# A change to a kernel

A Trainium2 kernel in raw Bass. Each change is traced through the code before it is run; then its result is given, and at the end why.

## The inputs

From the reference program:

~~~python
D_MODEL = 1024
BATCH = 1
SEQ = 1024
DEPTH = 1
GRID_W = 64
CTX_LEN = 256
RET_HEADS = 4
RET_DV = D_MODEL // (2 * RET_HEADS)
RET_DK = RET_DV // 2
HG_HEADS = 4
HG_DV = D_MODEL // (2 * HG_HEADS)
HG_DK = HG_DV
RET_QK_W = RET_HEADS * RET_DK
RET_V_W = RET_HEADS * RET_DV
HG_K_W = HG_HEADS * HG_DK
HG_V_W = HG_HEADS * HG_DV
PROJ_WIDTHS = (RET_QK_W, RET_QK_W, RET_V_W, RET_V_W, HG_K_W, HG_K_W, HG_K_W, HG_V_W, HG_V_W)
PROJ_W = sum(PROJ_WIDTHS)
CHUNK = 64
ROPE_BASE = 10000.0
EPS = 1e-6
N_EXPERTS = 32
TOP_K = 4
D_FF = D_MODEL
SWIGLU_LIMIT = 7.0
SWIGLU_ALPHA = 1.702
MOE_BLOCK = 128
kernel_name = "hybrid_retention_hgrn2_moe_dit"
_drawn_inputs = setup_inputs
def setup_inputs(seed: int = 0) -> dict:
    key = jax.random.key(seed)
    ks = jax.random.split(key, 20)
    f32 = jnp.float32
    sd = D_MODEL ** -0.5
    nrm = lambda k, s: jax.random.normal(k, s, f32)
    return {
        "x": nrm(ks[0], (BATCH, SEQ, D_MODEL)),
        "c": nrm(ks[1], (BATCH, D_MODEL)),
        "ctx": nrm(ks[2], (BATCH, CTX_LEN, D_MODEL)),
        "c_ctx": nrm(ks[3], (D_MODEL,)),
        "w_ada": nrm(ks[4], (DEPTH, D_MODEL, 6 * D_MODEL)) * sd,
        "b_ada": nrm(ks[5], (DEPTH, 6 * D_MODEL)) * 0.02,
        "norm_mix_w": 1.0 + 0.02 * nrm(ks[6], (DEPTH, D_MODEL)),
        "norm_ffn_w": 1.0 + 0.02 * nrm(ks[7], (DEPTH, D_MODEL)),
        "w_in": nrm(ks[8], (DEPTH, D_MODEL, PROJ_W)) * sd,
        "w_out": nrm(ks[9], (DEPTH, D_MODEL, D_MODEL)) * sd,
        "hg_lb": nrm(ks[10], (DEPTH + 1, 2, HG_K_W)) * 0.5,
        "hg_norm_w": 1.0 + 0.02 * nrm(ks[11], (DEPTH, HG_DV)),
        "router_w": nrm(ks[12], (DEPTH, D_MODEL, N_EXPERTS)) * sd,
        "router_b": nrm(ks[13], (DEPTH, N_EXPERTS)) * 0.01,
        "w1": nrm(ks[14], (DEPTH, N_EXPERTS, D_MODEL, 2 * D_FF)) * sd,
        "b1": nrm(ks[15], (DEPTH, N_EXPERTS, 2 * D_FF)) * 0.02,
        "w2": nrm(ks[16], (DEPTH, N_EXPERTS, D_FF, D_MODEL)) * (D_FF ** -0.5),
        "b2": nrm(ks[17], (DEPTH, N_EXPERTS, D_MODEL)) * 0.02,
        "norm_final_w": 1.0 + 0.02 * nrm(ks[18], (D_MODEL,)),
    }
def setup_inputs(seed=0):
    import zlib
    import numpy as np
    out = dict(_drawn_inputs(seed))
    spreads = {}
    factors = {'hg_lb': 2.714,
     'hg_norm_w': 2.982,
     'router_b': 2.855,
     'b1': 6.587,
     'b2': 8.0,
     'norm_final_w': 2.874}
    for name, (base, spread) in spreads.items():
        noise = np.random.default_rng([zlib.crc32(name.encode()), seed]).standard_normal(out[name].shape)
        drawn = base * np.exp(spread * noise) if base else spread * noise
        out[name] = jnp.asarray(drawn.astype(out[name].dtype))
    for name, factor in factors.items():
        out[name] = (out[name] * factor).astype(out[name].dtype)
    return out
~~~

## The kernel

This version passes the check below. Parts that the changes do not touch are left out, as marked.

~~~python
from contextlib import ExitStack
from itertools import accumulate
import math
import numpy as np
import concourse.bass as bass
from concourse import mybir
F32 = mybir.dt.float32
F32R = mybir.dt.float32r
U32 = mybir.dt.uint32
I32 = mybir.dt.int32
ALU = mybir.AluOpType
ACT = mybir.ActivationFunctionType
AX = mybir.AxisListType
P = 128
D = 1024
KT = D // P
CTX, SEQ = 256, 1024
CT, LT = CTX // P, SEQ // P
NT = CT + LT
# ... lines 20 to 24 left out
NE = 32
TOPK = 4
EPS = 1e-6
CAP = 256
LIMIT = 7.0
GLU_MAX = LIMIT / (1.0 + math.exp(-1.702 * LIMIT))
PARTS = SEQ // CAP
UNITS = NE + TOPK * SEQ // CAP
SLOTS = 4
WSLOT = 2048
# ... lines 35 to 40 left out
def constants():
    p = np.arange(P)
    f = np.float32
    out = {"ident": np.eye(P, dtype=f)}
# ... lines 45 to 73 left out
    e, part = np.arange(NE)[:, None], CAP * np.arange(PARTS)[None]
    out["unit_ids"] = np.concatenate([0 * e + np.arange(UNITS)[None], e, 0 * e + part, e * SEQ + part], 1).astype(f)
# ... lines 76 to 78 left out
class Steps:
    def __init__(self, engine, sem, base=0):
        self.engine, self.sem, self.base, self.n = engine, sem, base, 0
    def did(self, ins):
        self.n += 1
        ins.then_inc(self.sem, 1)
        return self.n
    def wait(self, n=None):
        self.engine.wait_ge(self.sem, self.base + (self.n if n is None else n))
    def link(self, ins):
        self.did(ins)
        self.wait()
class Machine:
    def __init__(self, nc, ctx):
        self.nc, self.ctx, self.sem_ctx, self.sems = nc, ctx, ctx, []
    def sb(self, name, shape, dt=F32):
        return self.ctx.enter_context(self.nc.sbuf_tensor(name, shape, dt))
# ... lines 96 to 99 left out
    def ps(self, name, shape=(P, 512), dt=F32):
        return self.ctx.enter_context(self.nc.psum_tensor(name, list(shape), dt))
    def sem(self, name):
        self.sems.append(self.sem_ctx.enter_context(self.nc.semaphore(name)))
        return self.sems[-1]
    def stage(self, keep):
        self.sem_ctx, self.sems, self.stale = ExitStack(), [], keep["stale"].sems
        old = keep["stale"]
        keep["stale"] = self
        self.ctx.callback(old.sem_ctx.close)
        return self
    def clear_stale(self, g):
        for x in self.stale:
            g.sem_clear(x)
def modulate(nc, m, dram, keep):
    with ExitStack() as ctx:
        t = Machine(nc, ctx).stage(keep)
        TURNS = 3
        xt = t.sb("xt", [P, NT, D])
        wa = [t.sb(f"wa{k}", [P, WSLOT]) for k in range(KT)]
        rows = t.sb("rows", [48, P])
        cols = t.sb("cols", [P, 48])
        scs = t.sb("scs", [P, 2, KT])
        square = t.sb("square", [P, D])
        ms = t.sb("ms", [P, NT])
        rstd = t.sb("rstd", [P, NT])
# ... lines 126 to 137 stand in the diff
        eps_set = t.sem("eps_set")
        squared = t.sem("squared")
        root_ready = t.sem("root_ready")
        normed = t.sem("normed")
        turned = t.sem("turned")
        evacuated = t.sem("evacuated")
        cols_turned = t.sem("cols_turned")
        cols_ready = t.sem("cols_ready")
# ... lines 146 to 159 stand in the diff
        @block.sync
        def _(sp):
            sp.dma_start(ident[:], dram["ident"]).then_inc(keep["const_in"], 16)
            sp.dma_start(rows[0:16, :], dram["b_ada"][0, 0:2 * D].rearrange("(r p) -> r p", p=P)).then_inc(c_in, 16)
            sp.dma_start(rows[16:24, :], dram["norm_mix_w"][0].rearrange("(r p) -> r p", p=P)).then_inc(c_in, 16)
            sp.dma_start(rows[24:40, :], dram["hg_lb"].rearrange("a b (r p) -> (a b r) p", p=P)).then_inc(c_in, 16)
            sp.dma_start(sc[:, 0, :], dram["c"][0].rearrange("(p k) -> p k", k=KT)).then_inc(c_in, 16)
            sp.dma_start(sc[:, 1, :], dram["c_ctx"].rearrange("(p k) -> p k", k=KT)).then_inc(c_in, 16)
            w = dram["w_ada"][0].rearrange("(p k) n -> p k n", k=KT)
            def load_x(i):
                src = dram["ctx"][0] if i < CT else dram["x"][0]
                r = i if i < CT else i - CT
                sp.dma_start(xt[:, i, :], src[r * P:(r + 1) * P, :]).then_inc(x_in[i], 16)
            for k in range(KT):
                sp.dma_start(wa[k][:], w[:, k, 0:WSLOT]).then_inc(w_ada_in[k], 16)
                for i in range(2 * k, min(2 * k + 2, NT)):
                    load_x(i)
            for half in range(2):
                load_value_weights(sp, dram, keep, half)
# ... lines 179 to 183 left out
        def _(act):
            def evacuate(i):
                for b in range(2):
                    n = 2 * i + b
                    act.wait_ge(turned, n + 1)
                    act.activation(uT[:, 4 * b:4 * b + 4, i * P:(i + 1) * P], tp[n % TURNS][:].rearrange("p (k t) -> p k t", k=4), ACT.Copy).then_inc(evacuated, 1)
            act.wait_ge(c_in, 80)
            act.activation(scs[:], sc[:], ACT.Sigmoid).then_inc(silu_part, 1)
            act.wait_ge(lb_part, 1)
            act.activation(lb[:], lbd[:], ACT.Sigmoid).then_inc(keep["lb_ready"], 1)
            act.wait_ge(eps_set, 1)
            for i in range(NT):
                act.wait_ge(x_in[i], 16)
                if i:
                    act.wait_ge(squared, i)
                act.activation(square[:], xt[:, i, :], ACT.Square, accum_out=ms[:, i:i + 1]).then_inc(squared, 1)
                act.wait_ge(squared, i + 1)
                act.activation(rstd[:, i:i + 1], ms[:, i:i + 1], ACT.Sqrt, scale=1.0 / D, bias=eps[:]).then_inc(root_ready, 1)
                if i >= 2:
# ... lines 203 to 255 stand in the diff
        def _(pe):
            pe.wait_ge(keep["const_in"], 16)
            pe.wait_ge(c_in, 80)
# ... lines 259 to 266 stand in the diff
                for b in range(2):
                    n = 2 * i + b
                    if n >= TURNS:
                        pe.wait_ge(evacuated, n - TURNS + 1)
# ... lines 271 to 277 stand in the diff
                    mm.then_inc(rows_done, 1)
# ... lines 279 to 294 stand in the diff
    at = h * P + (O_ZF, O_ZB, O_HQ)[i]
    sp.dma_start(keep["h_W"][n % 2], dram["w_in"][0].rearrange("(k p) n -> p k n", p=P)[:, :, at:at + P]).then_inc(keep["h_w_in"][n % 2], 16)
def load_value_weights(sp, dram, keep, half):
    w = dram["w_in"][0].rearrange("(k p) n -> p k n", p=P)[:, half * (KT // 2):(half + 1) * (KT // 2), O_HV:O_HV + 512]
    sp.dma_start(keep["slots"][2 + half][:].rearrange("p (k n) -> p k n", k=KT // 2), w).then_inc(keep["hv_w_in"][half], 16)
def hgrn2(nc, m, dram, keep):
    with ExitStack() as ctx:
        t = Machine(nc, ctx).stage(keep)
        HT = LT // 2
        HALF_TILE = LEVELS[0]
        HN = HT * P
        NL = len(LEVELS)
        DIFF = 8 * (NL - 1)
        NF, FB = len(FINE), 2 * FINE[0]
        KH = KT // 2
        GROUPS, PAIR = 8, 2 * P
        EARLY_FIRST = 2
        FIRST_ROWS = 4
        row_of = lambda x: NT - EARLY + (x + EARLY - 4) % EARLY
        slots, slots_r, uT, ulo, uhi, ident = keep["slots"], keep["slots_r"], keep["uT"], keep["uT_r"], keep["uhi"], keep["ident"]
# ... lines 315 to 325 left out
        assert B_at + 12 * HN + 4 * HT * STEP <= keep["rqk_at"] + 4 * NT * HEADS * P
# ... lines 327 to 329 left out
        ktok0 = t.sb("h_ktok", [P, NT, P])
# ... lines 331 to 349 left out
        val = t.sb("h_val", [P, NT, P])
        total = t.sb("h_total", [P, 2, NT])
# ... lines 352 to 373 left out
        pj = [t.ps(f"h_pj{i}") for i in range(2)]
        ps = [t.ps(f"h_ps{i}") for i in range(4)]
        po = t.ps("h_po")
        tb = [t.ps("h_tb"), po]
        ups = ps + tb
# ... lines 379 to 381 left out
        picked st_ready o_done squared mean_ready root_ready o_ready early_high early_low rows_done rows_taken""".split()
        S = {x: t.sem("h_" + x) for x in names}
# ... lines 384 to 393 left out
        def values_out(e):
            for i in range(4):
                e.wait_ge(v_out[i], 16 * ((NT - i + 3) // 4))
# ... lines 397 to 414 left out
        def ahead_pieces(h):
            return tuple((x[:].rearrange("p (i n) -> p i n", n=STEP), part) for x, part in ((aheadA, slice(0, AN)), (aheadB[h % 2], slice(AN, N))))
# ... lines 417 to 427 left out
        def gate_bank(x):
            return ps[x % 4] if x < LT else pj[x % 2]
# ... lines 430 to 432 left out
        def _(sp):
# ... lines 434 to 470 left out
            sp.dma_start(nw[:], dram["hg_norm_w"].to_broadcast((P, P))).then_inc(S["const_in"], 16)
# ... lines 472 to 474 left out
            for x in range(FIRST_ROWS, NT - 2):
                store_values(x)
            load_gate_weights(0)
            for x in range(NT - 2, NT):
# ... lines 479 to 506 left out
        def _(pe):
            def values(x, which):
                tok = slice(x * P, (x + 1) * P)
                out = ps[x % 4]
# ... lines 511 to 544 left out
            def output_gates(x):
# ... lines 546 to 548 left out
                elif x < 4:
                    pe.wait_ge(S["v_copied"], NT)
# ... lines 551 to 562 left out
            def early_rows(x):
                if x < 2:
                    pe.wait_ge(S["q_ready"], 2 * HEADS - 1 + x)
                else:
                    pe.wait_ge(S["rows_taken"], x - 1)
# ... lines 568 to 576 left out
                mm.then_inc(S["rows_done"], 1)
            def turn_keys(h, n):
# ... lines 579 to 585 left out
                for i in range(min(4, NT - 4 * g)):
                    c = 4 * g + i
                    tt = pe.transpose(tb[n % 2][:, i * P:(i + 1) * P], kdec[d][:, c * P:(c + 1) * P], ident[:])
                tt.then_inc(S["turned"], 1)
            def updates(h):
# ... lines 591 to 594 left out
                for n in range(6):
                    d, g = divmod(n, 3)
                    pe.wait_ge(S["ktok_ready"], 6 * h + n + 1)
                    for i in range(min(4, NT - 4 * g)):
# ... lines 599 to 601 left out
            def scores(h, j):
                half, i = divmod(j, HT)
                out = ps[j % 4]
# ... lines 605 to 640 left out
            def keep_warm(bank, n):
                for _ in range(n):
                    pe.matmul(bank[:, 0:P], ident[:], ident[:], start=True, stop=True)
            keep_warm(ps[3], 14)
# ... lines 645 to 652 left out
            for x in range(FIRST_ROWS, NT - 2):
# ... lines 654 to 656 left out
            for x in range(NT - 2, NT):
# ... lines 658 to 668 left out
            for h in range(HEADS):
# ... lines 670 to 696 left out
                if more:
                    for n in range(6):
                        turn_keys(h + 1, n)
                        if n in (0, 3):
                            keep_warm(ps[0], 10 if n == 0 else 5)
# ... lines 702 to 710 left out
                else:
                    keep_warm(ps[0], 16)
        @block.scalar
        def _(act):
            def high_rows(x):
# ... lines 716 to 718 left out
                act.activation(uhi[:, :, tok], uT[:, :, tok], ACT.Copy).then_inc(S["u_high"], 1)
            def high_values(half):
                act.wait_ge(keep["hv_w_in"][half], 16)
                act.activation(vhi[half][:], slots[2 + half][:], ACT.Copy).then_inc(S["vw_high"], 1)
            def high_chunk(n):
                act.wait_ge(w_in[n % 2], 16 * (n // 2 + 1))
                act.activation(Whi[n % 2], W[n % 2], ACT.Copy).then_inc(S["cw_high"], 1)
            def high_gates(pair):
                act.wait_ge(gw_in[pair], 16)
                act.activation(g_hi[pair][:], g_raw[pair][:], ACT.Copy).then_inc(S["gw_high"], 1)
            def high_early(half):
                act.wait_ge(keep["p_w_in"][half], 16)
                act.wait_ge(S["u_done"], 6 * HEADS)
                act.activation(early_hi[half][:], slots[half][:], ACT.Copy).then_inc(S["early_high"], 1)
            def value(x):
# ... lines 734 to 736 left out
                act.activation(vout[x % 4][:], ps[x % 4][:], ACT.Copy).then_inc(S["v_copied"], 1)
            def output_gate(x):
# ... lines 739 to 741 left out
                act.activation(gout[x % 2][:], gate_bank(x)[:, 0:PAIR], ACT.Copy).then_inc(S["g_copied"], 1)
            def copy_z(h, i):
# ... lines 744 to 751 left out
                act.activation(to, pj[i % 2][:, 0:z - a], ACT.Copy).then_inc(S["z_copied"], 1)
            def logs(h):
# ... lines 754 to 761 left out
                for d in range(2):
                    act.wait_ge(S["z_sig"], 4 * h + 2 * d + 2)
                    for (x, _), (to, _), (ahead, _) in zip(key_pieces(h, d), cum_pieces(h), ahead_pieces(h)):
                        act.activation(ahead[:, :, 1:STEP] if d else to, tiles(x) if d else x, ACT.Ln, scale=bound[:, h, d, 1:2], bias=bound[:, h, d, 0:1]).then_inc(S["logf"], 1)
            def key_decays(h):
                act.wait_ge(S["cumulated"], 6 * h + 3)
                act.wait_ge(S["u_done"], 6 * h)
                for x, part in cum_pieces(h):
                    for i, to in enumerate(range(part.start, part.stop, P)):
                        k = act.activation(kdec[0][:, to:to + P], tiles(x)[:, i], ACT.Exp, scale=-1.0, bias=tiles(x)[:, i, P - 1:P])
# ... lines 772 to 774 left out
                for x, part in ahead_pieces(h):
                    act.activation(tiles(kdec[1][:, part]), x[:, :, 0:P], ACT.Exp).then_inc(S["exped"], 1)
            def query_decays(h):
# ... lines 778 to 780 left out
                for half in range(2):
                    x = ahead_pieces(h)[half][0] if half else ahead_pieces(h)[half][0][:, CT:]
                    for i in range(HT):
                        k = act.activation(tiles(qdec[1])[:, half * HT + i], x[:, i, 0:P], ACT.Exp, scale=-1.0, bias=x[:, i, P:STEP])
                k.then_inc(S["exped"], 1)
            def totals(h):
                for x, part in cum_pieces(h):
                    act.activation(total[:, 0, part.start // P:part.stop // P], tiles(x)[:, :, P - 1], ACT.Exp).then_inc(S["totals"], 1)
                for x, part in ahead_pieces(h):
                    act.activation(total[:, 1, part.start // P:part.stop // P], x[:, :, P], ACT.Exp).then_inc(S["totals"], 1)
            def query_sig(h, j):
# ... lines 792 to 794 left out
                else:
                    act.wait_ge(S["v_done"], NT)
                act.activation(q[:, j * 512:(j + 1) * 512], pj[j][:], ACT.Tanh, scale=0.5).then_inc(S["q_sig"], 1)
            def turned_keys(h, n):
                d, g = divmod(n, 3)
                m_ = min(4, NT - 4 * g)
                act.wait_ge(S["turned"], 6 * h + max(3, n + 1) if d else 6 * h + n + 1)
                act.wait_ge(S["u_done"], 6 * h)
                act.activation(ktok[d][:, 4 * g:4 * g + m_, :], tb[n % 2][:, 0:m_ * P].rearrange("p (i n) -> p i n", i=m_), ACT.Copy).then_inc(S["ktok_ready"], 1)
            def gate_sig(h):
# ... lines 805 to 810 left out
                act.activation(gate_tanh(h), gate_tanh(h), ACT.Copy, scale=0.5, bias=0.5).then_inc(S["g_sig"], 1)
            def early_rows(x):
                act.wait_ge(S["rows_done"], x + 1)
# ... lines 814 to 817 left out
                if row_of(x) < NT - 4:
                    act.wait_ge(S["lev_ready"], 2 * HEADS - 1)
                    act.wait_ge(S["lev_sub"], DIFF * (HEADS - 1) + DIFF // 2)
                act.activation(keep["rqk"][:, row_of(x), :], pj[x % 2][:], ACT.Copy).then_inc(S["rows_taken"], 1)
            def first_level(h, half):
                act.wait_ge(S["s_done"], LT * h + half * HT)
                act.wait_ge(S["middles"], 4 * (h + 1))
                if h == 0 and half == 0:
                    act.wait_ge(S["v_done"], NT)
# ... lines 827 to 830 left out
                for i in range(HT):
                    mf, mb = fwd[:, i, 0, HALF_TILE - 1:HALF_TILE], bwd[:, i, 1, 0:1]
                    act.activation(k4[:, i, 0], fwd[:, i, 0], ACT.Exp, scale=-1.0, bias=mf)
                    k = act.activation(k4[:, i, 1], bwd[:, i, 1], ACT.Exp, bias=middle[:, h % 2, 1, half * HT + i:half * HT + i + 1])
                k.then_inc(S["lev_exp"], 1)
                for i in range(HT):
                    mf, mb = fwd[:, i, 0, HALF_TILE - 1:HALF_TILE], bwd[:, i, 1, 0:1]
                    act.activation(q4[:, i, 0], bwd[:, i, 0], ACT.Exp, scale=-1.0, bias=mb)
                    k = act.activation(q4[:, i, 1], fwd[:, i, 1], ACT.Exp, bias=middle[:, h % 2, 0, half * HT + i:half * HT + i + 1])
# ... lines 840 to 944 left out
        def _(g):
            def levels(h, half, which):
                g.wait_ge(S["s_done"], LT * h + half * HT)
                if h == 0 and half == 0:
                    g.wait_ge(S["v_done"], NT)
                    values_out(g)
                for l in which:
# ... lines 952 to 956 left out
                    mf = fwd[:, :, :, 0, hl - 1:hl].to_broadcast((P, HT, nb, hl))
                    mb = bwd[:, :, :, 1, 0:1].to_broadcast((P, HT, nb, hl))
# ... lines 959 to 961 left out
            def gates(h):
# ... lines 963 to 965 left out
                g.tensor_tensor(gate, gate, nw[:].unsqueeze(1).to_broadcast((P, LT, P)), ALU.mult).then_inc(S["gate_ready"], 1)
# ... lines 967 to 989 left out
        def _(v):
            c = Steps(v, S["dve"])
            def modulated(j):
                a, z = RNG[j]
                b = 1 if j == 0 else 0
                for k in range(KT):
                    v.tensor_scalar(uT[:, k, a:z], uT[:, k, a:z], keep["acol"][:, k, b:b + 1], keep["bcol"][:, k, b:b + 1], ALU.mult, ALU.add).then_inc(keep["u_ready"], 1)
# ... lines 997 to 1040 left out
            def decayed_keys(h, d):
# ... lines 1042 to 1044 left out
                for x, part in key_pieces(h, d):
                    v.tensor_tensor(kdec[d][:, part], kdec[d][:, part], x, ALU.mult).then_inc(S["dec_ready"], 1)
# ... lines 1047 to 1050 left out
            def level(h, half, l):
# ... lines 1052 to 1054 left out
                if l == 0:
                    v.wait_ge(S["s_done"], LT * h + half * HT)
                    if h == 0 and half == 0:
                        v.wait_ge(S["v_done"], NT)
# ... lines 1059 to 1065 left out
            def states(h, d):
# ... lines 1067 to 1072 left out
                U = lambda i: ups[3 * d + i // 4][:, (i % 4) * P:(i % 4 + 1) * P]
                x, a = state[d], total[:, d, :]
                s.link(v.tensor_copy(x[:, LT, :], U(d)))
                first, order = (0, range(LT - 1)) if d == 0 else (LT - 1, range(LT - 1, 0, -1))
                s.link(v.scalar_tensor_tensor(x[:, first, :], x[:, LT, :], a[:, 1 - d:2 - d], U(1 - d), ALU.mult, ALU.add))
                for j in order:
                    to = j + 1 if d == 0 else j - 1
                    s.link(v.scalar_tensor_tensor(x[:, to, :], x[:, j, :], a[:, CT + j:CT + j + 1], U(CT + j), ALU.mult, ALU.add))
                assert s.n == LT + 1
            def pick(h, j):
# ... lines 1083 to 1088 left out
                v.tensor_tensor(st[j % 2][:], ps[j % 4][:, 0:P], far[:], ALU.mult).then_inc(S["picked"], 1)
                v.tensor_tensor(picked[:], ps[j % 4][:, P:P + NF * FB].rearrange("p (r n) -> p r n", r=NF), masks[:], ALU.mult).then_inc(S["picked"], 1)
# ... lines 1091 to 1109 left out
            for x in range(6, NT):
# ... lines 1111 to 1114 left out
            for n, (src, sign) in enumerate([(keep["lb"], 1.0), (keep["oml"], 1.0), (keep["oml"], -1.0)]):
                v.tensor_scalar(bound[:, :, :, n], src[:].rearrange("p (d h) -> p h d", d=2), sign, None, ALU.mult).then_inc(S["bounds"], 1)
# ... lines 1117 to 1183 left out
def project_retention(nc, m, dram, keep):
    with ExitStack() as ctx:
# ... lines 1186 to 1197 left out
        pb = [t.ps(f"p_pb{i}") for i in range(4)]
        prow = t.ps("p_row")
        names = "w_high w_low done taken zeroed row_set ada_added row_summed row_ready row_out b_in trig_in g_sig turned_part turned".split()
        S = {x: t.sem("p_" + x) for x in names}
        w_in = keep["p_w_in"]
        JOBS = [(keep["rqk"], 0, NT - EARLY), (keep["rv"], 0, NT), (keep["rg"], CT, NT)]
        BASE = [0, NT - EARLY, 2 * NT - EARLY, 2 * NT - EARLY + LT]
        sc = keep["silu"]
# ... lines 1206 to 1213 left out
        def _(sp):
            wa = dram["w_ada"][0].rearrange("(p k) n -> p k n", k=KT)
            def load_ada(n):
# ... lines 1217 to 1219 left out
                sp.dma_start(land[n % LANDS], wa[:, k, (2 + c) * D:(3 + c) * D]).then_inc(ada_in[n % LANDS], 16)
# ... lines 1221 to 1243 left out
        def _(pe):
            def keep_warm(n):
                for _ in range(n):
                    pe.matmul(prow[:, 0:P], keep["ident"][:], keep["ident"][:], start=True, stop=True)
            for n, (_, first, end) in enumerate(JOBS):
                for i in range(first, end):
                    x = BASE[n] + i - first
                    if n == 1 and i == 6:
                        pe.wait_ge(S["row_set"], 1)
# ... lines 1253 to 1271 left out
        def _(act):
            def high(n, half):
                i = (2 * n + half) % SLOTS
                act.wait_ge(w_in[i], 16 * ((2 * n + half) // SLOTS + 1))
                act.activation(whi[i][:], slots[i][:], ACT.Copy).then_inc(S["w_high"], 1)
            for n, (to, first, end) in enumerate(JOBS):
                if n == 2:
                    act.wait_ge(S["row_summed"], 1)
                for i in range(first, end):
# ... lines 1281 to 1286 left out
                    if n < 2:
                        act.activation(to[:, i - first, :], pb[x % 4][:], ACT.Copy).then_inc(S["taken"], 1)
# ... lines 1289 to 1291 left out
        def _(v):
# ... lines 1293 to 1296 left out
            def add_ada(n):
# ... lines 1298 to 1300 left out
                if k == 0:
                    v.tensor_scalar(a, land[n % LANDS], sc[:, 0, k:k + 1], None, ALU.mult).then_inc(S["ada_added"], 1)
                else:
                    v.wait_ge(S["ada_added"], n - 3)
                    v.scalar_tensor_tensor(a, land[n % LANDS], sc[:, 0, k:k + 1], a, ALU.mult, ALU.add).then_inc(S["ada_added"], 1)
            v.memset(row_of[:], 0.0).then_inc(S["zeroed"], 1)
            v.wait_ge(S["zeroed"], 1)
            v.memset(row_of[:].rearrange("p j r -> p (j r)")[:, 0:KT * KT:KT + 1], 1.0).then_inc(S["row_set"], 1)
            added = 0
            for i in range(1, NT):
# ... lines 1311 to 1322 left out
            def rotate(i):
# ... lines 1324 to 1328 left out
                cb, sb = (z[:, i, :].unsqueeze(1).to_broadcast((P, 2 * HEADS, HALF)) for z in (cos, sin))
# ... lines 1330 to 1346 left out
def retention(nc, m, dram, keep):
    with ExitStack() as ctx:
        t = Machine(nc, ctx).stage(keep)
        rv, rqk, gate = keep["rv"], keep["rqk"], keep["rg"]
        kd = [t.sb(f"r_kd{i}", [P, NT, P]) for i in range(2)]
# ... lines 1352 to 1361 left out
        tb = [t.ps(f"r_tb{i}") for i in range(2)]
        pu = [t.ps(f"r_pu{i}") for i in range(3)]
        ps = t.ps("r_ps")
        po = [t.ps(f"r_po{i}") for i in range(2)]
        names = """rows_in power_set dve kd_ready qk_turned qT_ready kT_ready qdT_ready
        u_done states_ready s_done st_ready o_done squared mean_ready root_ready o_ready""".split()
        S = {x: t.sem("r_" + x) for x in names}
        o = keep["ret_o"]
        ident = keep["ident"]
        both = lambda h: rqk[:, CT:, h * P:(h + 1) * P]
# ... lines 1372 to 1380 left out
        def _(pe):
            def turn_qk(h):
                for g in range(2):
                    pe.wait_ge(S["qT_ready"], 2 * max(0, h - 1) + (g + 1 if h else 0))
                    pe.wait_ge(S["kT_ready"], 2 * max(0, h - 1) + (g + 1 if h else 0))
                    for i in range(4):
                        tt = pe.transpose(tb[g][:, i * P:(i + 1) * P], rqk[:, CT + 4 * g + i, h * P:(h + 1) * P], ident[:])
                    tt.then_inc(S["qk_turned"], 1)
# ... lines 1389 to 1396 left out
            def scores(h, g):
# ... lines 1398 to 1401 left out
                for i in range(4):
                    mm = pe.matmul(ps[:, i * P:(i + 1) * P], kT[h % 2][:, 4 * g + i, :], qT[h % 2][:, 4 * g + i, :], start=True, stop=True)
# ... lines 1404 to 1415 left out
            def keep_warm(bank, n):
                for _ in range(n):
                    pe.matmul(bank[:, 0:P], ident[:], ident[:], start=True, stop=True)
# ... lines 1419 to 1436 left out
        def _(g):
            def decayed_queries(h, k):
# ... lines 1439 to 1442 left out
                for b in range(2):
                    g.wait_ge(S["qdT_ready"], 4 * h + 2 * k + b)
                    row = rows[:, b, h].unsqueeze(1).to_broadcast((RDK, 4, P))
# ... lines 1446 to 1468 left out
        def _(act):
            def decayed_keys(h):
                if h >= 2:
                    act.wait_ge(S["u_done"], 3 * (h - 1))
                for b in range(2):
                    d = dcol[:, h, 2 + b:3 + b]
                    act.activation(kd[h % 2][:, 0:CT, b * RDK:(b + 1) * RDK], rqk[:, 0:CT, (HEADS + h) * RDK:(HEADS + h + 1) * RDK], ACT.Copy, scale=d)
                    x = act.activation(kd[h % 2][:, CT:, b * RDK:(b + 1) * RDK], both(h)[:, :, RDK:], ACT.Copy, scale=d)
                x.then_inc(S["kd_ready"], 1)
            def turned_qk(h):
                for g in range(2):
# ... lines 1480 to 1483 left out
                    act.activation(qT[h % 2][:, 4 * g:4 * g + 4, :], tb[g][0:RDK, :].rearrange("p (i n) -> p i n", i=4), ACT.Copy).then_inc(S["qT_ready"], 1)
                    act.activation(kT[h % 2][:, 4 * g:4 * g + 4, :], tb[g][RDK:, :].rearrange("p (i n) -> p i n", i=4), ACT.Copy).then_inc(S["kT_ready"], 1)
# ... lines 1486 to 1509 left out
        def _(v):
            c = Steps(v, S["dve"])
            def states(h):
# ... lines 1513 to 1516 left out
                U = lambda b, i: pu[i // 4][b * RDK:(b + 1) * RDK, (i % 4) * P:(i % 4 + 1) * P]
# ... lines 1518 to 1529 left out
            def masked(h, g):
# ... lines 1531 to 1533 left out
                v.tensor_tensor(st[h % 2][:, 4 * g:4 * g + 4, :], ps[:].rearrange("p (i n) -> p i n", i=4), decay[:, h].unsqueeze(1).to_broadcast((P, 4, P)), ALU.mult).then_inc(S["st_ready"], 1)
# ... lines 1535 to 1549 left out
def route(nc, m, dram, keep):
    with ExitStack() as ctx:
# ... lines 1552 to 1558 left out
        earlier = t.sb("o_earlier", [P, P])
# ... lines 1560 to 1571 left out
        part = t.sb("o_part", [P, D])
# ... lines 1573 to 1604 left out
        py = [t.ps(f"o_py{j}", [P, 2, 512]) for j in range(2)]
# ... lines 1606 to 1617 left out
        S = {n: t.sem("o_" + n) for n in names}
# ... lines 1619 to 1621 left out
        ident = keep["ident"]
# ... lines 1623 to 1625 left out
        yo, bias = keep["yo"], keep["bias"]
# ... lines 1627 to 1630 left out
        def _(sp):
# ... lines 1632 to 1635 left out
            for n, dst in enumerate((g1, shift, scale)):
                sp.dma_start(dst[:], dram["ada_rows"][:, n * D:(n + 1) * D].to_broadcast((P, D))).then_inc(S["const_in"], 16)
            sp.dma_start(fw[:], dram["norm_ffn_w"].to_broadcast((P, D))).then_inc(S["const_in"], 16)
# ... lines 1639 to 1641 left out
            sp.dma_start(rb[:], dram["router_b"].to_broadcast((P, NE))).then_inc(S["const_in"], 16)
# ... lines 1643 to 1651 left out
            sp.dma_start(g2rows[:], dram["ada_rows"][:, 3 * D:].to_broadcast((P, D))).then_inc(S["b2_in"], 16)
            sp.wait_ge(S["zeroed"], 1)
# ... lines 1654 to 1681 left out
        def _(pe):
            def turn_merged(i):
# ... lines 1684 to 1687 left out
                for n in range(2):
                    for k in range(4):
                        src = keep["ret_o"][:, k, i, :] if n == 0 else keep["hg_o"][:, i, k * P:(k + 1) * P]
                        tt = pe.transpose(tb[n][:, k * P:(k + 1) * P], src, ident[:])
                    tt.then_inc(S["m_turned"], 1)
# ... lines 1693 to 1727 left out
            def logits(i):
                pe.wait_ge(S["v_ready"], i + 1)
                pe.wait_ge(S["mlo_ready"], 2 * min(LT, i + 3))
                for n in range(2):
                    for k in range(4):
                        tt = pe.transpose(tb[n][:, k * P:(k + 1) * P], vv[i % 2][:, (4 * n + k) * P:(4 * n + k + 1) * P], ident[:])
                    tt.then_inc(S["v_turned"], 1)
# ... lines 1735 to 1753 left out
            def turn_gates(i):
                pe.wait_ge(S["gates_ready"], i + 1)
                pe.wait_ge(S["sum_ready"], min(i, LT - 3))
                pe.transpose(pg(i), gates4[i % 2][:].rearrange("p g e -> p (g e)"), ident[:]).then_inc(S["gates_turned"], 1)
# ... lines 1758 to 1823 left out
            for i in range(4):
                tt = pe.transpose(tb[0][:, i * P:(i + 1) * P], b1rows[:, i, :], ident[:])
            tt.then_inc(S["b1_turned"], 1)
# ... lines 1827 to 1829 left out
        def _(act):
            def high_rows(i):
                for n in range(2):
                    act.wait_ge(S["m_turned"], 2 * i + n + 1)
                    act.activation(mhi[i % 2][:, 4 * n:4 * n + 4, :], tb[n][:].rearrange("p (k n) -> p k n", k=4), ACT.Copy).then_inc(S["mhi_ready"], 1)
            def root(i):
# ... lines 1836 to 1840 left out
                act.activation(ms[i % 2][:], ms[i % 2][:], ACT.Sqrt, scale=1.0 / D, bias=eps[:]).then_inc(S["root_ready"], 1)
# ... lines 1842 to 1844 left out
            def turned_rows(i):
                for n in range(2):
                    act.wait_ge(S["v_turned"], 2 * i + n + 1)
                    act.wait_ge(S["logits_done"], i)
                    act.activation(vT[:, 4 * n:4 * n + 4, :], tb[n][:].rearrange("p (k n) -> p k n", k=4), ACT.Copy).then_inc(S["vT_ready"], 1)
            act.wait_ge(S["set"], 3)
            for j in range(SLOTS):
                act.wait_ge(keep["w_out_in"][j], 16)
                act.activation(whi[j][:], raw[j][:], ACT.Copy).then_inc(S["whi_made"], 1)
                if j == 0:
                    high_rows(0)
            def high_gates(i):
                act.wait_ge(S["gates_turned"], i + 1)
                act.wait_ge(S["shared_done"], 2 * max(0, i - 1))
                act.activation(gT[i % 2][:], pg(i), ACT.Copy).then_inc(S["gates_high"], 1)
            for i in range(LT):
# ... lines 1861 to 1868 left out
                if i == 2:
                    act.wait_ge(S["b2_scaled"], 1)
                    act.activation(b2rows[:], b2raw[:], ACT.Copy).then_inc(S["b2_high"], 1)
                if i == LT - 1:
                    act.activation(warm[:], eps[:], ACT.Sqrt)
                if i == 2:
                    act.wait_ge(S["bias_one"], 1)
                    act.activation(bias[:], yo[:].rearrange("p b n -> p (b n)"), ACT.Copy).then_inc(S["bias_high"], 1)
# ... lines 1877 to 1883 left out
            for x_ in xg:
                act.activation(x_[:].rearrange("p (k n) -> p k n", n=P), ident[:].unsqueeze(1).to_broadcast((P, KT, P)), ACT.Copy, scale=0.0).then_inc(S["xg_set"], 1)
# ... lines 1886 to 1889 left out
            for i in range(RING - 1):
                act.wait_ge(keep["w_in"][i], 16)
                act.activation(whi[i][:], raw[i][:], ACT.Copy).then_inc(S["first_high"], 1)
            act.wait_ge(S["first_high"], RING - 1)
        @block.vector
        def _(v):
# ... lines 1896 to 1901 left out
            def residual(i):
# ... lines 1903 to 1908 left out
                v.tensor_tensor(h[:], part[:], h[:], ALU.add).then_inc(S["h_ready"], 1)
# ... lines 1910 to 1931 left out
            def choose(i):
# ... lines 1933 to 1937 left out
                v.tensor_tensor(ex[:, i, :], top[:, i, 0:TOPK], top[:, i, 0:1].to_broadcast((P, TOPK)), ALU.subtract).then_inc(S["top_ready"], 1)
# ... lines 1939 to 1957 left out
            def gates_by_expert(i):
# ... lines 1959 to 1964 left out
                v.tensor_copy(gates4[i % 2][:], gate_of[:].unsqueeze(1).to_broadcast((P, 4, NE))).then_inc(S["gates_ready"], 1)
# ... lines 1966 to 1985 left out
            v.memset(yo[:], 0.0).then_inc(S["zeroed"], 1)
# ... lines 1987 to 1995 left out
            for i in range(LT):
# ... lines 1997 to 2016 left out
                if i == 2:
# ... lines 2018 to 2022 left out
                    v.tensor_tensor(bias[rows], yo[rows].rearrange("p b n -> p (b n)"), bias[rows].bitcast(F32), ALU.subtract).then_inc(S["bias_ready"], 1)
# ... lines 2024 to 2142 left out
def experts(nc, m, dram, keep):
    with ExitStack() as ctx:
# ... lines 2145 to 2150 left out
        whi, yo, bias = keep["whi"], keep["yo"], keep["bias"]
# ... lines 2152 to 2159 left out
        bcol = t.sb("e_bcol", [P, 2 * KT])
# ... lines 2161 to 2174 left out
        S = {n: t.sem("e_" + n) for n in names}
        total_in = [t.sem(f"e_total_in{i}") for i in range(LT)]
        gath = keep["gath"]
        ident, U, own = keep["ident"], keep["units"], keep["own"]
        assert nc.sbuf_base <= keep["top"]
        FIRST, GROUPS = 2, 8
        ACC_OF = [0, 1, 2, 0]
# ... lines 2182 to 2198 left out
        def _(sp):
            n_units = units_of(sp)
            before_last = sp.snap(sp.value_load(U[0:1, 2 * UNITS + 1:2 * UNITS + 2], min_val=1, max_val=UNITS - 2))
            sp.dma_start(g2[:], dram["ada_rows"][:, 3 * D:].to_broadcast((P, D))).then_inc(S["const_in"], 16)
# ... lines 2203 to 2217 left out
            sp.dma_start(raw[3][:, 0:D], dram["norm_final_w"].rearrange("(a n) -> a n", a=1).to_broadcast((P, D))).then_inc(keep["nw_in"], 16)
# ... lines 2219 to 2308 left out
        def _(pe):
            n_units = units_of(pe)
            def turn(src, at, bank):
                for k in range(4):
                    tt = pe.transpose(tb[bank][:, k * P:(k + 1) * P], src[:, (4 * at + k) * P:(4 * at + k + 1) * P], ident[:])
# ... lines 2314 to 2422 left out
        def _(act):
            act.sem_inc(S["whi_made"], RING - 1)
            n_units = units_of(act)
            def high(i, u):
                act.wait_ge(w_in[i % PIECES], (u + i // PIECES) * 16 + 16)
                act.wait_ge(S["piece_done"], u * PIECES + max(0, i - RING + 1))
                act.activation(whi[i % RING][:], raw[i % PIECES][:], ACT.Copy).then_inc(S["whi_made"], 1)
            def high_part(to, k4, b, g, count, step):
                act.wait_ge(S["turned"], count)
                act.activation(to[:, 4 * k4:4 * k4 + 4, b * P:(b + 1) * P], tb[g % 2][:].rearrange("p (k n) -> p k n", k=4), ACT.Copy).then_inc(S["hi_made"], step)
            for r in range(FIRST):
                high_part(xhi, r, 0, r, r + 1, 1)
            with act.Fori(0, n_units) as u:
                cnt = count_of(act, u)
                base = u * GROUPS + FIRST
                def body(nb):
                    def part(to, k4, b, g):
                        high_part(to, k4, b, g, base + TURNED[nb][g], STEP[nb][g])
                    def act_part(hf):
# ... lines 2442 to 2444 left out
                        else:
                            act.wait_ge(S["act_ready"], u * 2 + (hf + 1))
                            act.activation(ahi[:, 4 * hf:4 * hf + 4, :], by_column(lin), ACT.Copy).then_inc(S["hi_made"], STEP[nb][g])
                    def swished(hf):
                        act.wait_ge(S["act_ready"], u * 2 + hf)
                        if nb == 2:
                            act.wait_ge(S["glu_ready"], u * 2 + (hf + 1))
                            src = glu
                        else:
                            act.wait_ge(S["piece_done"], u * PIECES + (4 * hf + 2))
                            src = acc[ACC_OF[2 * hf]]
                        act.activation(swish[:, 0:nb], src[:, 0:nb], ACT.Gelu_apprx_sigmoid).then_inc(S["swish_made"], 1)
                    act.wait_ge(S["a_passed"], u)
                    act.activation(spark[:], ident[0:1, 0:1], ACT.Gelu_apprx_sigmoid).then_inc(S["a_passed"], 1)
# ... lines 2459 to 2490 left out
        def _(v):
# ... lines 2492 to 2502 left out
            def pick(u):
                v.tensor_copy(pick1[0:2 * NE], own[0:2 * NE, bass.ds(u, 1)].to_broadcast((2 * NE, P))).then_inc(S["pick_ready"], 1)
                v.tensor_copy(bcol[:], keep["b1T"][:, :, bass.ds(expert_of(v, u), 1)].rearrange("p c e -> p (c e)")).then_inc(S["bcol_ready"], 1)
# ... lines 2506 to 2513 left out
            with v.Fori(0, n_units) as u:
# ... lines 2515 to 2521 left out
                def body(nb):
                    def part(to, hi, k4, b, g):
# ... lines 2524 to 2617 left out
def build(nc, dram, stages=99):
    with ExitStack() as ctx:
# ... lines 2620 to 2628 left out
        keep = dict(
# ... lines 2630 to 2633 left out
            ident=m.sb("ident", [P, P]), const_in=m.sem("const_in"),
# ... lines 2635 to 2676 left out
~~~

## The check

Each version is built for the chip and then run in the instruction-level simulator with its race detector on. The run must end, and the outputs must be finite and agree with the reference within bounds. A version can fail by a data race, a semaphore race, a deadlock, NaN or inf, wrong values, a read of memory that it has not written, or a refusal by the build. The simulator fills memory that was never written with NaN and refuses most reads of bytes that still belong to an earlier tile.

## Change 1, to the kernel above

~~~diff
--- before.py
+++ after.py
@@ -126,12 +126,12 @@
         eps = t.sb("eps", [P, 1])
         acol, bcol = keep["acol"], keep["bcol"]
         lbd = t.sb("lbd", [P, 8])
-        adar = t.sb("adar", [2, 4, 512])
-        part = t.sb("part", [P, 2, 512])
-        of_row = t.sb("of_row", [P, 2, 2])
+        QUAD = P // 4
+        adar = t.sb("adar", [P, 512])
+        both = t.sb("both", [P, KT, QUAD])
         tp = [t.ps(f"tp{i}") for i in range(TURNS)]
         pa = t.ps("pa")
-        pr = [t.ps(f"pr{i}") for i in range(4)]
+        pr = t.ps("pr")
         x_in = [t.sem(f"x_in{i}") for i in range(NT)]
         w_ada_in = [t.sem(f"w_ada_in{k}") for k in range(KT)]
         c_in = t.sem("c_in")
@@ -146,14 +146,12 @@
         silu_part = t.sem("silu_part")
         s_ready = t.sem("s_ready")
         rows_done = t.sem("rows_done")
-        rows_taken = t.sem("rows_taken")
         rows_copied = t.sem("rows_copied")
         ada_cols = t.sem("ada_cols")
         dve = t.sem("mod_dve")
         lb_part = t.sem("lb_part")
         zeroed = t.sem("mod_zeroed")
-        row_set = t.sem("mod_row_set")
-        part_added = t.sem("mod_part_added")
+        both_set = t.sem("both_set")
         uT, lb, oml, sc = keep["uT"], keep["lb"], keep["oml"], keep["silu"]
         ident = keep["ident"]
         block = ctx.enter_context(nc.Block())
@@ -203,53 +201,37 @@
                     evacuate(i - 2)
             evacuate(NT - 2)
             evacuate(NT - 1)
-            for j in (2, 3):
-                act.wait_ge(rows_done, 1 + j // 3)
-                act.activation(adar[:, j, :], pr[j][0:2, :], ACT.Copy).then_inc(rows_copied, 1)
         @block.vector
         def _(v):
             c = Steps(v, dve)
             v.memset(eps[:], EPS).then_inc(eps_set, 1)
+            v.memset(both[:], 0.0).then_inc(zeroed, 1)
             v.wait_ge(silu_part, 1)
             v.tensor_tensor(sc[:], sc[:], scs[:], ALU.mult).then_inc(s_ready, 1)
+            v.wait_ge(zeroed, 1)
+            v.wait_ge(s_ready, 1)
+            v.tensor_copy(both[:, :, 0:2], sc[:].rearrange("p b k -> p k b")).then_inc(both_set, 1)
             v.wait_ge(cols_turned, 1)
             v.tensor_copy(cols[:, 0:40], pa[:, 64:104]).then_inc(cols_ready, 1)
             v.wait_ge(cols_ready, 1)
             v.tensor_tensor(lbd[:], cols[:, 24:32], cols[:, 32:40], ALU.subtract).then_inc(lb_part, 1)
             v.wait_ge(keep["lb_ready"], 1)
             v.tensor_scalar(oml[:], lb[:], -1.0, 1.0, ALU.mult, ALU.add).then_inc(keep["lb_ready"], 1)
-            v.memset(of_row[:], 0.0).then_inc(zeroed, 1)
-            v.wait_ge(zeroed, 1)
-            v.memset(of_row[:].rearrange("p b r -> p (b r)")[:, 0:4:3], 1.0).then_inc(row_set, 1)
             def norm(i):
                 r = rstd[:, i:i + 1]
                 v.wait_ge(root_ready, i + 1)
                 c.link(v.reciprocal(r, r))
                 v.tensor_scalar(xt[:, i, :], xt[:, i, :], r, None, ALU.mult).then_inc(normed, 1)
-            def add_part(k):
-                v.wait_ge(w_ada_in[k], 16)
-                if k:
-                    v.wait_ge(part_added, 2 * k)
-                for b in range(2):
-                    src = wa[k][:, 3 * 512:]
-                    if k == 0:
-                        v.tensor_scalar(part[:, b, :], src, sc[:, b, k:k + 1], None, ALU.mult).then_inc(part_added, 1)
-                    else:
-                        v.scalar_tensor_tensor(part[:, b, :], src, sc[:, b, k:k + 1], part[:, b, :], ALU.mult, ALU.add).then_inc(part_added, 1)
-            v.wait_ge(s_ready, 1)
-            for k in range(KT):
-                for i in range(2 * k - 2, min(2 * k, NT)):
-                    if i >= 0:
-                        norm(i)
-                add_part(k)
+            for i in range(NT):
+                norm(i)
             v.wait_ge(rows_done, 1)
-            for j in range(2):
-                v.tensor_copy(adar[:, j, :], pr[j][0:2, :]).then_inc(rows_taken, 1)
+            v.tensor_copy(adar[:], pr[:]).then_inc(rows_copied, 1)
             v.wait_ge(ada_cols, 1)
-            pv = pa[:, 0:32].rearrange("p (j b) -> p j b", b=2)
-            bias = cols[:, 0:16]
-            c.did(v.tensor_tensor(bcol[:], pv[:, 0:8, :], bias[:, 0:8].unsqueeze(2).to_broadcast((P, 8, 2)), ALU.add))
-            c.link(v.tensor_tensor(acol[:], pv[:, 8:16, :], bias[:, 8:16].unsqueeze(2).to_broadcast((P, 8, 2)), ALU.add))
+            pv = pa[:].rearrange("p (s j r) -> p j s r", s=4, j=4)[:, :, :, 0:2]
+            bias = cols[:, 0:16].rearrange("p (j s) -> p j s", s=4)
+            by_part = lambda x: x[:].rearrange("p (j s) b -> p j s b", s=4)
+            c.did(v.tensor_tensor(by_part(bcol), pv[:, 0:2], bias[:, 0:2].unsqueeze(3).to_broadcast((P, 2, 4, 2)), ALU.add))
+            c.link(v.tensor_tensor(by_part(acol), pv[:, 2:4], bias[:, 2:4].unsqueeze(3).to_broadcast((P, 2, 4, 2)), ALU.add))
             c.link(v.scalar_tensor_tensor(acol[:], acol[:], 1.0, cols[:, 16:24].unsqueeze(2).to_broadcast((P, 8, 2)), ALU.add, ALU.mult))
             c.wait()
         @block.tensor
@@ -259,8 +241,8 @@
             pe.transpose(pa[:, 64:104], rows[0:40, :], ident[0:40, 0:40]).then_inc(cols_turned, 1)
             def ada_products(k):
                 pe.wait_ge(w_ada_in[k], 16)
-                for j in range(3):
-                    mm = pe.matmul(pr[j][0:2, :], sc[:, :, k], wa[k][:, j * 512:(j + 1) * 512], start=(k == 0), stop=(k == KT - 1))
+                for j in range(4):
+                    mm = pe.matmul(pr[j * QUAD:(j + 1) * QUAD, :], both[:, k, :], wa[k][:, j * 512:(j + 1) * 512], start=(k == 0), stop=(k == KT - 1))
                 return mm
             def turn(i):
                 pe.wait_ge(normed, i + 1)
@@ -271,7 +253,7 @@
                     for k in range(4):
                         tt = pe.transpose(tp[n % TURNS][:, k * P:(k + 1) * P], xt[:, i, (4 * b + k) * P:(4 * b + k + 1) * P], ident[:])
                     tt.then_inc(turned, 1)
-            pe.wait_ge(s_ready, 1)
+            pe.wait_ge(both_set, 1)
             for k in range(KT):
                 mm = ada_products(k)
                 if k == KT - 1:
@@ -279,16 +261,10 @@
                 for i in range(2 * k - 2, min(2 * k, NT)):
                     if i >= 0:
                         turn(i)
-            pe.wait_ge(row_set, 1)
-            pe.wait_ge(part_added, 2 * KT)
-            for b in range(2):
-                mm = pe.matmul(pr[3][0:2, :], of_row[:, b, :], part[:, b, :], start=(b == 0), stop=(b == 1))
-            mm.then_inc(rows_done, 1)
             pe.wait_ge(cols_ready, 1)
-            pe.wait_ge(rows_taken, 2)
-            pe.wait_ge(rows_copied, 2)
-            for j in range(16):
-                tt = pe.transpose(pa[:, 2 * j:2 * j + 2], adar[0:2, j // 4, j % 4 * P:(j % 4 + 1) * P], ident[0:2, 0:2])
+            pe.wait_ge(rows_copied, 1)
+            for n in range(4):
+                tt = pe.transpose(pa[:, n * P:(n + 1) * P], adar[:, n * P:(n + 1) * P], ident[:])
             tt.then_inc(ada_cols, 1)
 def load_recurrence_weights(sp, dram, keep, n):
     h, i = divmod(n, 3)
~~~

### Trace

1. Hunks in order.
 - SBUF: `adar` goes from [2, 4, 512] to [P, 512], `both` [P, 8, 32] is new, `part` and `of_row` go. PSUM: four banks `pr[i]` become one bank `pr`.
 - Semaphores: `rows_taken`, `row_set` and `part_added` go, `both_set` comes.
 - ScalarE: the two copies of `pr[2]`, `pr[3]` go.
 - VectorE: zeroes `both`, copies `sc` into its columns 0:2, loses `of_row` and `add_part`, runs `norm(i)` for 0 to 9, copies `pr` whole, and builds `acol`, `bcol` from new views of `pa`.
 - TensorE: four matmuls per k into 32-partition slices of `pr`, a start wait on `both_set`, no separate final product, four full transposes instead of sixteen small ones.

2. Space. The three old tensors took 8192 + 4096 + 16 = 12304 bytes per partition; the new ones take 2048 + 1024 = 3072. PSUM use is 3 + 1 + 1 = 5 banks. Both shrink, so no space sum is needed.

3. Who writes `both` before TensorE reads it? `v.memset(both[:], 0.0).then_inc(zeroed, 1)` covers all 256 words. `v.wait_ge(zeroed, 1)` and `v.wait_ge(s_ready, 1)` precede `v.tensor_copy(both[:, :, 0:2], ...)`. The waits order both the overwrite after the memset and the read of `sc` after the in-place product. The copy increments `both_set`, and TensorE has `pe.wait_ge(both_set, 1)` before k = 0. Columns 2 to 31 are zero, not unwritten. The view "p b k -> p k b" of [P, 2, 8] has shape [P, 8, 2], which matches.

4. Matmul shapes and placement. The stationary operand `both[:, k, :]` is 128 by 32, the moving one 128 by 512, and the output is `pr[j * QUAD:(j + 1) * QUAD, :]`, 32 by 512 fp32, one bank exactly. Start partitions are 0, 32, 64, 96. The Trainium skill's TensorE page allows column tiles at exactly those starts, taken from the output's first partition. The operands start at partition 0 with K = 128, so all four share the full row span.

5. Can four open groups in one bank clear each other? At k = 0 each j has `start=True`, and k = 1..7 add. The Trainium skill's PSUM page makes the cleared region the bank times the quadrants written, and calls groups in different quadrants of one bank independent. j = 0 touches quadrant 0 only, j = 3 quadrant 3 only. At k = 7, j = 3 the stop lands. The row tile is the same throughout, so the row-tile collision does not arise. Closed by the slice bounds.

6. Completion. `mm` returned from `ada_products(7)` is the j = 3 matmul, and `mm.then_inc(rows_done, 1)` hangs on it. The TensorE page states that matmuls complete in program order, so `rows_done` = 1 covers all 32. VectorE does `v.wait_ge(rows_done, 1)` before `v.tensor_copy(adar[:], pr[:])`. All 128 partitions of `pr` were written, with rows other than 32j and 32j+1 zero as long as the weights are finite. No uninitialised read.

7. Waits on removed semaphores. `row_set`, `part_added` and `rows_taken` lose both sides together. `rows_copied` has one increment, on the VectorE copy, and one wait for 1. `rows_done` has one increment and one wait for 1.

8. Deadlock by hand. TensorE first transposes `rows` and raises `cols_turned`, then waits for `both_set`. VectorE raises `both_set` before it waits for `cols_turned`, and `silu_part` needs only `c_in` at 80. ScalarE then waits for `lb_part`, which VectorE raises before it waits on `lb_ready`.
 Tile trip i = 0: ScalarE raises `root_ready` 1, VectorE norms, TensorE turns tiles 0 and 1 at k = 1. Middle, i = 5: ScalarE raises `root_ready` 6, then evacuates tile 3; TensorE turns it at k = 2, needing `normed` 4, already possible. Last: tiles 8 and 9 turn at k = 5; n = 19 needs `evacuated` 17, which is met by ScalarE in its final evacuations. k = 6 and 7 turn nothing, then `rows_done` comes. VectorE's `norm(9)` does not depend on `rows_done`. No cycle.

9. Final transposes. `pa[:, n * P:(n + 1) * P]` from `adar[:, n * P:(n + 1) * P]` with the full identity gives pa[p, 128n + 32j + b] = ada[b, 512j + 128n + p]. The old content pa[:, 64:104] is overwritten at n = 0; `pe.wait_ge(cols_ready, 1)` puts that after VectorE's copy. `pe.wait_ge(rows_copied, 1)` orders the read of `adar`. `ada_cols` is on the fourth transpose, and VectorE waits for it, so no collision in the bank.

10. Index check of the views. "p (s j r) -> p j s r" with s = 4, j = 4 gives r = 32, kept to 0:2. So pv[p, j, s, b] is chunk 4j + s. `bias` splits the 16 columns as (j s), also chunk 4j + s. Shift is chunks 0..7, j = 0, 1, to `bcol`; scale is 8..15, j = 2, 3, to `acol`. `by_part` splits the 8 chunks with s = 4, so j is 2. For j = 1, s = 2: column 512 + 256 + p = 768 + p, chunk 6, bias column 6, bcol row 6. Shapes are all (P, 2, 4, 2).

11. Operand legality there: three free dims plus partition fit the 4-D tensor layout, with one PSUM input and one SBUF input. The output is fp32 in SBUF. The in-place `acol` step follows `c.link`, whose wait covers the earlier `c.did` too.

12. What ordering went with ScalarE's removed copies? Formerly `rows_copied` = 2 came after `evacuate(NT - 1)`, so TensorE and VectorE left the stage behind every `uT` write. Now `evacuated` reaches 20, but the largest wait is 17. The next stage's `modulated` reads `uT`, and `clear_stale` clears `evacuated`. Is anything left to order the last three evacuations? Only the end of `nc.Block()`. Other cross-stage reuse leans on it: `clear_stale` has no wait in its body. An all-engine barrier is described as a drain and wait on each engine, and the PSUM page says a drain waits for the engine to go fully idle. With such a block end the ScalarE writes have landed. The code at block exit and the waits in the left-out part of `hgrn2` are not printed. The final `c.wait()` and `act.wait_ge(S["first_high"], RING - 1)` leave a doubt that the exit alone suffices. The suspicion stays small but open.

13. Weighing. Data, indices, quadrants and counts all close. The riskiest new access is the four interleaved accumulation groups in the single bank `pr`, closed by `pr[j * QUAD:(j + 1) * QUAD, :]` with one quadrant each. The remaining risk is the unwaited tail of `evacuated`, which would show as a race between stages if the block end did not drain. The forecast is a pass.

Verdict before the run: it passes the check (chance of passing: 80 in 100).

### Result

The version passed the check. It also gave the right result on a Trainium2 chip.

## Why change 1 passed

A near version failed with a data race:

~~~text
PsumBankConflict: PSUM bank conflict (core 0): Activation READ(pr) and the earlier DVE READ(pr) both use PSUM bank 4, partitions 0-31, and nothing orders them: the earlier instruction is DVE instruction #28 and engine Activation is only synchronized with DVE instructions through #27.
Prior Instruction I-241 : DVE TensorCopy wait:S[rows_done]>=1 out=[dt.float32@adar_set:[[512, 128], [1, 256]]] in=[dt.float32@pr_set:[[512, 128], [1, 256]]]  update:S[rows_copied]++1
[cut]
~~~

From that version to this one:

~~~diff
--- before.py
+++ after.py
@@ -202,6 +202,4 @@
             evacuate(NT - 2)
             evacuate(NT - 1)
-            act.wait_ge(rows_done, 1)
-            act.activation(adar[:, 256:], pr[:, 256:], ACT.Copy).then_inc(rows_copied, 1)
         @block.vector
         def _(v):
@@ -228,5 +226,5 @@
                 norm(i)
             v.wait_ge(rows_done, 1)
-            v.tensor_copy(adar[:, 0:256], pr[:, 0:256]).then_inc(rows_copied, 1)
+            v.tensor_copy(adar[:], pr[:]).then_inc(rows_copied, 1)
             v.wait_ge(ada_cols, 1)
             pv = pa[:].rearrange("p (s j r) -> p j s r", s=4, j=4)[:, :, :, 0:2]
@@ -265,5 +263,5 @@
                         turn(i)
             pe.wait_ge(cols_ready, 1)
-            pe.wait_ge(rows_copied, 2)
+            pe.wait_ge(rows_copied, 1)
             for n in range(4):
                 tt = pe.transpose(pa[:, n * P:(n + 1) * P], adar[:, n * P:(n + 1) * P], ident[:])
~~~

Four accumulation groups now share the single bank `pr = t.ps("pr")`, at `pr[j * QUAD:(j + 1) * QUAD, :]`. Each `start=True` covers one 32-partition quadrant, and the PSUM page says groups in different quadrants of a bank are independent. `mm.then_inc(rows_done, 1)` sits on the last of the 32 matmuls, which complete in order.

The other easy break is the evacuation. The message states the checker's rule: two engines using one PSUM bank on the same partitions need an order, even for two reads. In the near version DVE read `pr[:, 0:256]` and ScalarE read `pr[:, 256:]`. Both waited only for `rows_done`, so DVE instruction #28 and the Activation read were unordered on bank 4, partitions 0-31; disjoint columns did not help. Here `v.tensor_copy(adar[:], pr[:]).then_inc(rows_copied, 1)` is the sole reader, after `v.wait_ge(rows_done, 1)`, and ScalarE's copies are gone.

The kernel before the change also split the read between two engines, but DVE took `pr[0]`, `pr[1]` and ScalarE `pr[2]`, `pr[3]`, which are separate banks. The PSUM page measured ScalarE-read with VectorE-read on one bank and quadrant as a collision on trn2; no chip run of the near version is shown.

The trace in hindsight. Steps 5 and 6 carry most of the forecast: one quadrant per group, and one `rows_done` covering 32 matmuls before the copy. The trace lists the removed ScalarE copies and the single VectorE copy, but never asks whether two engines could read the one bank `pr`, the danger that the near version exposes; step 13 names only the accumulation groups as the riskiest access. Recounted: 12304 and 3072 bytes, 5 banks, `evacuated` 20 against a largest wait of 17. Step 12's doubt about the last three evacuations rests on unprinted block-exit code and unprinted parts of `hgrn2`. The pass shows that the checker saw no race there, without saying which line orders it; the one correct chip run does not prove the ordering.

To carry over. When results from several PSUM banks are packed into one, check that accumulation groups open at once, each with its own `start=True`, keep their own 32-partition quadrants, and that no two engines evacuate the same bank and quadrant unordered, even as reads of disjoint columns.
